# A change to a kernel

A Trainium2 kernel in Tile for eight cores. Each change is traced through the code before it is run; then its result is given, and at the end why.

## The inputs

From the reference program:

~~~python
D_MODEL = 1024
BATCH = 1
SEQ = 512
DEPTH = 2
N_MIXERS = 2
N_A = (DEPTH + 1) // 2
N_B = DEPTH // 2
D_RNN = D_MODEL
LRU_BLOCKS = 16
LRU_BW = D_RNN // LRU_BLOCKS
LRU_CONV = 4
LRU_C = 8.0
RWKV_N = 64
RWKV_H = D_MODEL // RWKV_N
R_DECAY = 64
R_AAA = 64
R_GATE = 160
GN_EPS = 64e-5
D_FF = 3 * D_MODEL
FFN_CONV = 3
RMS_EPS = 1e-6
kernel_name = 'hybrid_rglru_rwkv7_convffn'
~~~

The reference program's inputs, by name, type and shape, before any split over the cores:

~~~text
x: bfloat16 [1, 512, 1024]
lru_norm: bfloat16 [1, 1024]
lru_w_in: bfloat16 [1, 1024, 2048]
lru_b_in: bfloat16 [1, 2048]
lru_conv_w: bfloat16 [1, 4, 1024]
lru_conv_b: bfloat16 [1, 1024]
lru_gate_w: bfloat16 [1, 2, 16, 64, 64]
lru_gate_b: bfloat16 [1, 2, 16, 64]
lru_lambda: bfloat16 [1, 1024]
lru_w_out: bfloat16 [1, 1024, 1024]
lru_b_out: bfloat16 [1, 1024]
rwkv_norm: bfloat16 [1, 1024]
rwkv_mix: bfloat16 [1, 6, 1024]
rwkv_w_rkv: bfloat16 [1, 3, 1024, 1024]
rwkv_w0: bfloat16 [1, 1024]
rwkv_w1: bfloat16 [1, 1024, 64]
rwkv_w2: bfloat16 [1, 64, 1024]
rwkv_a0: bfloat16 [1, 1024]
rwkv_a1: bfloat16 [1, 1024, 64]
rwkv_a2: bfloat16 [1, 64, 1024]
rwkv_g1: bfloat16 [1, 1024, 160]
rwkv_g2: bfloat16 [1, 160, 1024]
rwkv_k_k: bfloat16 [1, 1024]
rwkv_k_a: bfloat16 [1, 1024]
rwkv_r_k: bfloat16 [1, 16, 64]
rwkv_ln_w: bfloat16 [1, 1024]
rwkv_ln_b: bfloat16 [1, 1024]
rwkv_w_out: bfloat16 [1, 1024, 1024]
ffn_norm: bfloat16 [2, 1024]
ffn_w_up: bfloat16 [2, 1024, 6144]
ffn_conv_w: bfloat16 [2, 3, 3072]
ffn_conv_b: bfloat16 [2, 3072]
ffn_w_down: bfloat16 [2, 3072, 1024]
final_norm: bfloat16 [1024]
~~~

## The kernel

This version passes the check below. Parts that the changes do not touch are left out, as marked.

~~~python
import concourse.bass as bass
from concourse import mybir
ACT = mybir.ActivationFunctionType
OP = mybir.AluOpType
BF = mybir.dt.bfloat16
F32 = mybir.dt.float32
I32 = mybir.dt.int32
CORES = ("core_a", "core_b", "hbm")
GROUPS = [list(range(8))]
AXX = mybir.AxisListType.X
T = 128
NCH = 4
SEQ = 512
# ... lines 14 to 86 stand in the diff
        "lru_conv_w": last(3), "lru_conv_b": last(2),
        "lru_gate_w": (None, None, CORES, None, None),
        "lru_gate_b": (None, None, CORES, None),
        "lru_lambda": last(2), "lru_w_out": last(3), "lru_b_out": last(2),
        "rwkv_norm": last(2), "rwkv_mix": last(3), "rwkv_w_rkv": last(4),
        "rwkv_w0": last(2), "rwkv_w2": last(3), "rwkv_a0": last(2), "rwkv_a2": last(3),
        "rwkv_g2": last(3), "rwkv_k_k": last(2), "rwkv_k_a": last(2),
        "rwkv_r_k": (None, CORES, None), "rwkv_ln_w": last(2), "rwkv_ln_b": last(2),
# ... lines 95 to 126 stand in the diff
        vraw = [lt([64, 128], BF, "vraw0"), lt([64, 128], BF, "vraw1")]
        nrow = [0, 0]
        def vrow(name, ap, n, eng, k):
            r0 = nrow[k]
            eng.dma_start(out=vraw[k][r0:r0 + n, :], in_=ap)
# ... lines 132 to 135 left out
        idf = ct([128, 128], F32, "idf")
        GP.memset(idf[:], 0.0)
        GP.affine_select(out=idf[:], in_=idf[:], compare_op=OP.not_equal, fill=1.0, base=0,
                         pattern=[[-1, 128]], channel_multiplier=1)
        ti = wt([128, 64], I32, "ti", 1)
        si = wt([128, 64], I32, "si", 1)
        GP.iota(ti[:], pattern=[[1, 64]], base=0, channel_multiplier=0)
        GP.iota(si[:], pattern=[[0, 64]], base=0, channel_multiplier=1)
        vrow("lnorm", flat("lru_norm"), 8, GP, 0)
        vrow("lam", flat("lru_lambda"), 1, GP, 0)
        vrow("cw", flat("lru_conv_w"), 4, GP, 0)
# ... lines 147 to 153 stand in the diff
        SY.dma_start(out=w_in[:, :, 128:256], in_=wi[:, :, bass.ds(pid * 128 + 1024, 128)])
        SY.dma_start(out=w_in[:, :, 0:128], in_=wi[:, :, bass.ds(pid * 128, 128)])
        gwbd = ct([128, 2, 128], BF, "gwbd")
        V.memset(gwbd[:], 0.0)
        for n in range(2):
            A.dma_start(out=gwbd[64 * n:64 * n + 64, :, 64 * n:64 * n + 64],
                        in_=ins["lru_gate_w"][0, :, n].rearrange("g c d -> c g d"))
        xo = lt([128, NCH, 128], BF, "xo")
        SY.dma_start(out=xo[:], in_=x[0, :, bass.ds(pid * 128, 128)].rearrange("(c p) d -> p c d", p=128))
        vrow("fcw", flat("ffn_conv_w"), 18, GP, 1)
        vrow("fnorm", flat("ffn_norm"), 2, GP, 1)
        vrow("rnorm", flat("rwkv_norm"), 1, GP, 1)
        vrow("mix", flat("rwkv_mix"), 6, GP, 1)
        vrow("w0", flat("rwkv_w0"), 1, GP, 1)
        vrow("a0", flat("rwkv_a0"), 1, GP, 1)
        vrow("k_k", flat("rwkv_k_k"), 1, GP, 1)
        vrow("k_a", flat("rwkv_k_a"), 1, GP, 1)
        vrow("r_k", flat("rwkv_r_k"), 1, GP, 1)
        vrow("ln_w", flat("rwkv_ln_w"), 1, GP, 1)
        vrow("ln_b", flat("rwkv_ln_b"), 1, GP, 1)
        vrow("fin", flat("final_norm"), 1, GP, 1)
        w_lo = ct([128, 8, 128], BF, "w_lo")
# ... lines 176 to 187 stand in the diff
        def load_dn(l, r):
            SY.dma_start(out=w_dn[l][:, 6 * r:6 * r + 6, :],
                         in_=ins["ffn_w_down"][l].rearrange("(r p) c -> p r c", p=128)[:, 6 * r:6 * r + 6, :])
# ... lines 191 to 195 left out
        def load_rwkv():
            SY.dma_start(out=l1w[:, :, 0:64], in_=ins["rwkv_w1"][0].rearrange("(r p) c -> p r c", p=128))
            SY.dma_start(out=l1w[:, :, 64:128], in_=ins["rwkv_a1"][0].rearrange("(r p) c -> p r c", p=128))
            SY.dma_start(out=l1w[:, :, 128:288], in_=ins["rwkv_g1"][0].rearrange("(r p) c -> p r c", p=128))
            SY.dma_start(out=l2w[0:64, 0, :], in_=ins["rwkv_w2"][0])
            SY.dma_start(out=l2w[64:128, 1, :], in_=ins["rwkv_a2"][0])
            SY.dma_start(out=l2w[:, 2, :], in_=ins["rwkv_g2"][0, 0:128])
            SY.dma_start(out=l2w[0:32, 3, :], in_=ins["rwkv_g2"][0, 128:160])
# ... lines 204 to 208 left out
        def gate_load(src):
            if not late:
                return
            kind, i = late.pop(0)
            if kind == "rkv":
                GP.tensor_copy(w_rkv[:, i, 0, 0:1], src)
                SY.dma_start(out=w_rkv[:, i], in_=ins["rwkv_w_rkv"][0, i].rearrange("(r p) c -> p r c", p=128))
            elif kind == "ro":
                GP.tensor_copy(w_ro[:, 0, 0:1], src)
                SY.dma_start(out=w_ro[:], in_=ins["rwkv_w_out"][0].rearrange("(r p) c -> p r c", p=128))
            elif kind == "up":
                GP.tensor_copy(w_up[1][:, 0, 384 * i:384 * i + 1], src)
                load_up(1, i)
            else:
                GP.tensor_copy(w_dn[1][:, 6 * i, 0:1], src)
                load_dn(1, i)
# ... lines 225 to 272 left out
        dv = ct([128, 16], F32, "dv")
        A.activation(dv[:, 2:3], vc("lam"), ACT.Abs)
        A.activation(dv[:, 3:4], dv[:, 2:3], ACT.Exp, scale=-1.0)
        A.activation(dv[:, 4:5], dv[:, 3:4], ACT.Ln, bias=1.0)
        V.tensor_scalar(dv[:, 0:2], vec[:, rows["gb"]:rows["gb"] + 2], 0.5, None, op0=OP.mult)
        V.tensor_scalar(dv[:, 5:6], vc("lam"), -1.0, 0.0, op0=OP.mult, op1=OP.max)
        V.tensor_tensor(dv[:, 6:7], dv[:, 4:5], dv[:, 5:6], OP.add)
# ... lines 280 to 291 stand in the diff
            yield v(1, 1)
            V.tensor_scalar(ii[:, 0:n], x_.bitcast(I32), 1, None, op0=OP.logical_shift_right)
            V.tensor_scalar(h[:, 0:n], x_, -0.5, None, op0=OP.mult)
            yield v(1)
            V.tensor_scalar(y[:, 0:n].bitcast(I32), ii[:, 0:n], -1, 0x5f3759df, op0=OP.mult, op1=OP.add)
            for it in range(3 if n == 1 else 2):
                if n == 1:
# ... lines 299 to 301 left out
                    V.tensor_scalar(y[:, 0:1], t[:, 0:1], 1.5, y[:, 0:1], op0=OP.add, op1=OP.mult)
                    if it == 1:
                        break
                else:
                    yield v(1)
                    V.tensor_tensor(t[:, 0:n], y[:, 0:n], y[:, 0:n], OP.mult)
                    yield v(1)
                    V.tensor_tensor(t[:, 0:n], t[:, 0:n], h[:, 0:n], OP.mult)
# ... lines 310 to 339 stand in the diff
        evh0 = [Ev() for _ in range(NCH)]
        evU = [Ev() for _ in range(2)]
        evHS = [Ev() for _ in range(2)]
        evL = [Ev() for _ in range(2)]
        evX = Ev()
        evW = Ev()
        TL = 256
# ... lines 347 to 357 stand in the diff
            V.tensor_scalar(ms[:], ss[:], 1.0 / 1024, RMS_EPS, op0=OP.mult, op1=OP.add)
# ... lines 359 to 365 stand in the diff
                c = 2 * k + i
                for hf in range(2):
                    yield ("acq", 1)
                    pt = PS([128, 4, T], BF)
# ... lines 370 to 376 stand in the diff
                    else:
                        yield a(512)
                        A.copy(dst, pt[:])
                    yield ("rel", 1)
                yield ("set", evh0[c], 200)
        def g_w():
            yield ("V", 500)
            for j in range(4):
                V.tensor_scalar(dl[:, j, :], idb[:], vc("cw", j), None, op0=OP.mult)
            yield ("V", 1000)
            for r in range(8):
                if r < 3:
                    A.activation(w_ing[:, r, :], w_in[:, r, :], ACT.Copy, scale=vc("lnorm", r))
                else:
                    V.tensor_scalar(w_ing[:, r, :], w_in[:, r, :], vc("lnorm", r), None, op0=OP.mult)
            yield ("set", evW, 100)
            yield ("acq", 1)
            px = PS([128, NCH, T], BF)
            yield p(512)
            for c in range(NCH):
                PE.transpose(px[:, c, :], xo[:, c, :], idb[:])
            yield a(512)
            A.copy(X[:], px[:])
            yield ("rel", 1)
            yield ("set", evX, 100)
        def g_lru(c):
            t0 = c * TL
            for k in (2 * c, 2 * c + 1):
                yield ("wait", evh0[k])
            yield ("wait", evW)
            yield ("acq", 2)
            pu = PS([128, 2, TL])
# ... lines 409 to 415 stand in the diff
            yield ("set", evU[c], 0)
            if c > 0:
                yield ("wait", evU[c - 1])
            yb = wt([128, TL], BF, "yb")
            yield a(TL)
            A.activation(yb[:], pu[:, 0, :], ACT.Gelu_apprx_tanh, bias=vc("b_y"))
            pc = PS([128, TL])
            yield p(4 * TL)
            for j in range(4):
                PE.matmul(pc[:], lhsT=dl[:, j, :], rhs=U[:, t0 + j:t0 + j + TL], start=j == 0, stop=j == 3)
            xr = wt([128, TL], BF, "xr")
            yield v(TL)
            V.tensor_scalar(xr[:], pc[:], vc("cb"), None, op0=OP.add)
            yield ("rel", 1)
            pgt = PS([128, 2, TL])
            yield p(2 * TL)
# ... lines 432 to 457 left out
            A.activation(sr[:], sq[:], ACT.Sqrt)
            bt = wt([128, TL], F32, "bt")
            yield v(TL)
            V.scalar_tensor_tensor(bt[:], ti_[:], 1.0, xr[:], op0=OP.add, op1=OP.mult)
            b2 = wt([128, TL], F32, "b2")
            yield v(TL)
            V.scalar_tensor_tensor(b2[:], bt[:], 0.5, sr[:, 0, :], op0=OP.mult, op1=OP.mult)
            if c > 0:
                yield ("wait", evHS[c - 1])
            yield v(2 * TL)
            V.tensor_tensor_scan(HS[:, t0:t0 + TL], sr[:, 1, :], b2[:],
                                 0.0 if c == 0 else HS[:, t0 - 1:t0], op0=OP.mult, op1=OP.add)
            yield ("set", evHS[c], 0)
            ho = wt([128, TL], BF, "ho")
            yield v(TL)
            V.tensor_tensor(ho[:], HS[:, t0:t0 + TL], yb[:], OP.mult)
# ... lines 474 to 486 stand in the diff
            GP.tensor_scalar(df[:, j, :], idb[:], vc("fcw", j), None, op0=OP.mult)
        V.tensor_scalar(dv[:, 8:9], vc("w0"), 0.5, None, op0=OP.mult)
# ... lines 489 to 496 stand in the diff
            A.activation(s[:], X[:, c, :], ACT.Square)
            yield ("acq", 1)
# ... lines 499 to 503 left out
            V.tensor_scalar(sv[:], pn[:], 128 * RMS_EPS, None, op0=OP.add)
            yield ("rel", 1)
            yield SEND
            xchg(stat[n][c][:].rearrange("p (r o) -> p r o", o=1), sv[:], repeat="R p o -> S p R o")
            yield ("set", ev, 1300)
# ... lines 509 to 528 left out
        def ffn(l, c, n, evs):
            yield ("wait", evs)
# ... lines 531 to 534 left out
            yield ("rel", 1)
            yield SEND
            allgather(hF[l][c][:], h_[:])
            e1 = Ev()
            yield ("set", e1, 2000)
            yield ("wait", e1)
            h = hF[l][c]
            yield ("acq", 3)
            pgate = PS([128, 3, T])
            pup = PS([128, 3, T])
            for f in range(3):
                yield p(8 * T)
                for r in range(8):
                    PE.matmul(pgate[:, f, :], lhsT=w_up[l][:, r, f * 128:(f + 1) * 128], rhs=h[:, r, :],
                              start=r == 0, stop=r == 7)
            yield a(384)
            A.copy(Gt[l][:, :, 2 + c * T:2 + (c + 1) * T], pgate[:])
            if l == 0:
                gate_load(Gt[0][:, 0, 2 + c * T:3 + c * T])
            yield ("set", evG[l][c], 0)
            for f in range(3):
                yield p(8 * T)
                for r in range(8):
                    PE.matmul(pup[:, f, :], lhsT=w_up[l][:, r, 384 + f * 128:384 + (f + 1) * 128], rhs=h[:, r, :],
                              start=r == 0, stop=r == 7)
            if c > 0:
                yield ("wait", evG[l][c - 1])
# ... lines 562 to 570 left out
            yield a(384)
            A.activation(ge[:], pcv[:], ACT.Gelu_apprx_tanh)
            fo = wt([128, 3, T], BF, "fo", 4)
            yield v(384)
            V.tensor_tensor(fo[:], pup[:], ge[:], OP.mult)
            yield ("rel", 3)
            yield SEND
            allgather(fhid[l][c][:].rearrange("p r f t -> p r (f t)"), fo[:].rearrange("p f t -> p (f t)"))
            e2 = Ev()
            yield ("set", e2, 3500)
            yield ("wait", e2)
            yield ("acq", 1)
            pd = PS([128, T])
            i = 0
            for r in range(8):
                yield p(3 * T)
                for f in range(3):
                    PE.matmul(pd[:], lhsT=w_dn[l][:, r * 3 + f, :], rhs=fhid[l][c][:, r, f, :], start=i == 0, stop=i == 23)
                    i += 1
            yield v(T)
            V.tensor_tensor(X[:, c, :], X[:, c, :], pd[:], OP.add)
            yield ("rel", 1)
            if l == 0:
                gate_load(X[:, c, 0:1])
        H1 = ct([128, 1 + SEQ], BF, "H1")
        GP.memset(H1[:, 0:1], 0.0)
        cs = ct([128, 1 + SEQ], F32, "cs")
        GP.memset(cs[:, 0:1], 0.0)
        lh = [ct([128, 3, 16], BF, f"lh{c}") for c in range(NCH)]
        for c in range(NCH):
            GP.memset(lh[c][:], 0.0)
        evH1 = [Ev() for _ in range(NCH)]
        evcs = [Ev() for _ in range(NCH)]
        evS = [Ev() for _ in range(NCH)]
        st = [dict() for _ in range(NCH)]
        HP = [slice(0, 64), slice(64, 128)]
        v3 = lambda ap: ap.rearrange("p (s t) -> p s t", s=2)
        def g_lora(c, ev_in, evE, evTA):
            s_ = st[c]
            t0 = c * T
            yield ("wait", ev_in)
# ... lines 612 to 633 left out
            yield ("wait", e)
# ... lines 635 to 654 left out
            if c > 0:
                yield ("wait", evcs[c - 1])
# ... lines 657 to 668 left out
            E = wt([128, 2, 65], F32, "E", 3)
            F = wt([128, 2, 64], F32, "F", 3)
# ... lines 671 to 676 left out
            yield ("set", evE, 0)
        def rwkv(c, evs):
            s_ = st[c]
            t0 = c * T
            if c == 0:
                yield ("acq", 1)
                pg = PS([128, 1])
                yield p(16)
                PE.matmul(pg[:], lhsT=l2w[:, 2, :], rhs=onesb[:, 0:1], start=True, stop=False)
                PE.matmul(pg[:], lhsT=l2w[:, 3, :], rhs=onesb[:, 0:1], start=False, stop=True)
                yield v(1)
                V.tensor_scalar(dv[:, 12:13], pg[:], 0.5, None, op0=OP.mult)
                yield ("rel", 1)
            yield ("wait", evs)
            pb_ = yield from norm_bc(1, c)
            yield v(T)
            V.scalar_tensor_tensor(H1[:, 1 + t0:1 + t0 + T], X[:, c, :], vc("rnorm"), pb_[:], op0=OP.mult, op1=OP.mult)
            yield ("rel", 1)
            yield ("set", evH1[c], 0)
            if c > 0:
                yield ("wait", evH1[c - 1])
            xx = wt([128, T], BF, "xx")
            yield v(T / 2)
            V.tensor_tensor(xx[:], H1[:, t0:t0 + T], H1[:, 1 + t0:1 + t0 + T], OP.subtract)
            lo = wt([128, 8, 3, 16], BF, "lo", 4)
            yield v(T, T, T)
            for j in range(3):
                V.scalar_tensor_tensor(lo[:, :, j, :], xx[:].rearrange("p (s t) -> p s t", s=8), vc("mix", 3 + j),
                                       H1[:, 1 + t0:1 + t0 + T].rearrange("p (s t) -> p s t", s=8),
                                       op0=OP.mult, op1=OP.add)
            yield SEND
            xchg(lin[c][:], lo[:].rearrange("p s j t -> p s (j t)"), rearrange="R p S f -> S p R f")
            ev_in, evE, evTA = Ev(), Ev(), Ev()
            yield ("set", ev_in, 1600)
            yield ("spawn", g_lora(c, ev_in, evE, evTA))
            mo = wt([128, 3, T], BF, "mo", 4)
            yield v(T, T, T)
            for j in range(3):
                V.scalar_tensor_tensor(mo[:, j, :], xx[:], vc("mix", j), H1[:, 1 + t0:1 + t0 + T], op0=OP.mult, op1=OP.add)
            yield SEND
            allgather(mixg[c][:].rearrange("p r j t -> p r (j t)"), mo[:].rearrange("p j t -> p (j t)"))
            e = Ev()
            yield ("set", e, 3500)
            yield ("wait", e)
            yield ("acq", 2)
            pr = PS([128, 3, T])
            for s in (1, 0, 2):
                yield p(8 * T)
                for r in range(8):
                    PE.matmul(pr[:, s, :], lhsT=w_rkv[:, s, r, :], rhs=mixg[c][:, r, s, :], start=r == 0, stop=r == 7)
            ksq = wt([128, T], BF, "ksq")
            yield a(T)
            A.activation(ksq[:], pr[:, 1, :], ACT.Square, scale=vc("k_k"))
            rkv = wt([128, 3, T], F32, "rkv", 3)
            yield a(384)
            A.copy(rkv[:], pr[:])
            gate_load(rkv[:, 0, 0:1])
            rr, kr, vr = rkv[:, 0, :], rkv[:, 1, :], rkv[:, 2, :]
            yield ("rel", 1)
            pn = PS([128, 2])
            yield p(16)
            PE.matmul(pn[:], lhsT=ksq[:], rhs=boc[:], start=True, stop=True)
            vv = wt([128, T], BF, "vv", 3)
            yield g(T)
            GP.tensor_copy(vv[:], vr)
# ... lines 742 to 747 left out
            V.tensor_copy(rne[:], rn[:, 0:2].unsqueeze(2).to_broadcast([128, 2, 64]))
# ... lines 749 to 755 left out
            yield ("wait", evTA)
# ... lines 757 to 761 left out
            GP.tensor_scalar(ea[:], ta[:], dv[:, 10:11], dv[:, 11:12], op0=OP.mult, op1=OP.add)
# ... lines 763 to 768 left out
            yield ("wait", evE)
            E, F = s_["E"], s_["F"]
            AR = wt([128, 2, T], BF, "AR", 3)
            bb = wt([128, T], BF, "bb", 3)
            kt = wt([128, T], BF, "kt", 3)
            yield v(T, T, T, T)
            V.tensor_tensor(v3(AR[:, 0, :]), v3(kk[:]), E[:, :, 0:64], OP.mult)
            V.tensor_tensor(v3(bb[:]), v3(nk[:]), F[:], OP.mult)
            V.tensor_tensor(v3(kt[:]), v3(kp[:]), F[:], OP.mult)
            V.tensor_tensor(v3(AR[:, 1, :]), v3(rr), E[:, :, 1:65], OP.mult)
            s_.update(AR=AR, kt=kt, bb=bb, vv=vv)
            def g_bonus(ev):
                rk = wt([128, T], BF, "rk")
                yield v(T)
                V.scalar_tensor_tensor(rk[:], rr, vc("r_k"), kp[:], op0=OP.mult, op1=OP.mult)
                yield ("acq", 1)
# ... lines 785 to 790 left out
                yield ("rel", 1)
                s_["bv"] = bv
                yield ("set", ev, 0)
            evB = Ev()
            yield ("acq", 3)
# ... lines 796 to 885 left out
            yield ("wait", evZ)
# ... lines 887 to 912 left out
            if c > 0:
                yield ("wait", evS[c - 1])
# ... lines 915 to 977 left out
            yield ("wait", evB)
# ... lines 979 to 987 left out
            yield ("wait", e)
# ... lines 989 to 996 left out
        def chunk(c):
            yield ("wait", evL_t[c // 2])
            yield ("acq", 1)
            po = PS([128, T])
            o = (c % 2) * T
            yield p(8 * T)
            for r in range(8):
                PE.matmul(po[:], lhsT=w_lo[:, r, :], rhs=hidL[c // 2][:, r, o:o + T], start=r == 0, stop=r == 7)
            yield v(T)
            V.scalar_tensor_tensor(X[:, c, :], po[:], vc("b_out"), X[:, c, :], op0=OP.add, op1=OP.add)
            yield ("rel", 1)
            e = [Ev() for _ in range(4)]
            yield from norm_send(0, c, e[0])
            yield from ffn(0, c, 0, e[0])
            yield from norm_send(1, c, e[1])
            yield from rwkv(c, e[1])
            yield from norm_send(2, c, e[2])
            yield from ffn(1, c, 2, e[2])
            yield from norm_send(3, c, e[3])
            xg = wt([128, T], BF, "xg")
            yield v(T / 2)
            V.tensor_scalar(xg[:], X[:, c, :], vc("fin"), None, op0=OP.mult)
            yield ("acq", 1)
            pt = PS([128, T], BF)
            yield p(T)
            PE.transpose(pt[:], xg[:], idb[:])
            fo = wt([128, T], BF, "fout", 4)
            yield a(T)
            A.copy(fo[:], pt[:])
            yield ("rel", 1)
            yield SEND
            allgather(fin[c][:], fo[:])
            e2 = Ev()
            yield ("set", e2, 2100)
            yield ("wait", e[3])
            y = yield from norm_rstd(3, c)
            yield ("wait", e2)
            ob = fin[c][:].rearrange("p r t -> p (r t)")
            yield v(300)
# ... lines 1036 to 1043 stand in the diff
~~~

## The check

Each version is built for the chip and then run in the instruction-level simulator with its race detector on. The run must end, and the outputs must be finite and agree with the reference within bounds. A version can fail by a data race, a semaphore race, a deadlock, NaN or inf, wrong values, a read of memory that it has not written, or a refusal by the build. The simulator fills memory that was never written with NaN and refuses most reads of bytes that still belong to an earlier tile. Tile gives a tile its slot at its first write; tiles of one tag take their slots in the order in which the code first writes them, while other ready work may be reordered; a deadlock over slots is found when the kernel is built.

## Change 1, to the kernel above

~~~diff
--- before.py
+++ after.py
@@ -14,73 +14,6 @@
 KAPPA = 0.5 * 0.6065306597126334
 RMS_EPS = 1e-6
 GN_EPS = 64e-5
-class Ev:
-    def __init__(self):
-        self.t = None
-class Weaver:
-    def __init__(self, psum=8):
-        self.free = {}
-        self.streams = []
-        self.psum = psum
-    def add(self, gen, prio, t=0.0):
-        self.streams.append([gen, prio, t, None])
-    def run(self):
-        for st in self.streams:
-            st[3] = next(st[0], None)
-        while self.streams:
-            best, bk = None, None
-            progressed = False
-            for st in list(self.streams):
-                req = st[3]
-                while req is not None:
-                    k = req[0]
-                    if k == "set":
-                        req[1].t = st[2] + req[2]
-                    elif k == "wait":
-                        if req[1].t is None:
-                            break
-                        st[2] = max(st[2], req[1].t)
-                    elif k == "acq":
-                        if self.psum < req[1]:
-                            break
-                        self.psum -= req[1]
-                    elif k == "rel":
-                        self.psum += req[1]
-                    elif k == "spawn":
-                        self.streams.append([req[1], st[1], st[2], next(req[1], None)])
-                    else:
-                        break
-                    progressed = True
-                    req = next(st[0], None)
-                st[3] = req
-                if req is None:
-                    self.streams.remove(st)
-                    progressed = True
-                    continue
-                if req[0] in ("wait", "acq"):
-                    continue
-                start = max(self.free.get(req[0], 0.0), st[2])
-                key = (start, st[1])
-                if bk is None or key < bk:
-                    best, bk = st, key
-            if progressed:
-                continue
-            assert best is not None, "weave: no runnable stream"
-            req = best[3]
-            end = bk[0] + req[1]
-            self.free[req[0]] = end
-            best[2] = end + 150.0
-            best[3] = next(best[0], None)
-def v(*ns):
-    return ("V", sum(65 + n / 0.96 for n in ns))
-def a(*ns):
-    return ("A", sum(170 + n / 1.2 for n in ns))
-def p(cols):
-    return ("P", cols * 0.5)
-def g(*ns):
-    return ("G", sum(120 + 2.0 * n for n in ns))
-STAGGER = 2000.0
-SEND = ("G", 60)
 def input_shard_spec():
     last = lambda n: tuple([None] * (n - 1) + [CORES])
     return {
@@ -95,32 +28,374 @@
         "rwkv_w_out": last(3), "ffn_norm": last(2), "ffn_conv_w": last(3),
         "ffn_conv_b": last(2), "ffn_w_down": last(3), "final_norm": last(1),
     }
+class Root:
+    def __init__(self, shape, dt, make, real=None, tag=None):
+        self.shape, self.dt, self.make, self.real, self.tag = tuple(shape), dt, make, real, tag
+        self.writes, self.reads, self.users = [], [], []
+    def get(self):
+        if self.real is None:
+            self.real = self.make()
+        return self.real
+def _split(pat):
+    out, grp = [], None
+    for tok in pat.replace("(", " ( ").replace(")", " ) ").split():
+        if tok == "(":
+            grp = []
+        elif tok == ")":
+            out.append(grp)
+            grp = None
+        elif grp is not None:
+            grp.append(tok)
+        else:
+            out.append([tok])
+    return out
+class Lz:
+    def __init__(self, root, shape, box, f, dt, raw=False):
+        self.root, self.shape, self.box, self.f, self.dt, self.raw = root, tuple(shape), box, f, dt, raw
+    def __getitem__(self, idx):
+        if not isinstance(idx, tuple):
+            idx = (idx,)
+        idx = idx + (slice(None),) * (len(self.shape) - len(idx))
+        shape, box = [], []
+        for i, n in zip(idx, self.shape):
+            if isinstance(i, slice):
+                r = range(*i.indices(n))
+                shape.append(len(r))
+                box.append((r[0], r[-1] + 1))
+            else:
+                box.append((i, i + 1))
+        return Lz(self.root, shape, tuple(box) if self.raw else self.box, lambda: self.f()[idx], self.dt)
+    def rearrange(self, pat, **kw):
+        lhs, rhs = (_split(x) for x in pat.split("->"))
+        sz = dict(kw)
+        for g_, n in zip(lhs, self.shape):
+            unk = [t for t in g_ if t not in sz]
+            k = 1
+            for t in g_:
+                k *= sz.get(t, 1)
+            if unk:
+                sz[unk[0]] = n // k
+        shape = []
+        for g_ in rhs:
+            k = 1
+            for t in g_:
+                k *= sz[t]
+            shape.append(k)
+        return Lz(self.root, shape, self.box, lambda: self.f().rearrange(pat, **kw), self.dt)
+    def unsqueeze(self, d):
+        s = list(self.shape)
+        s.insert(d, 1)
+        return Lz(self.root, s, self.box, lambda: self.f().unsqueeze(d), self.dt)
+    def to_broadcast(self, shape):
+        return Lz(self.root, shape, self.box, lambda: self.f().to_broadcast(shape), self.dt)
+    def bitcast(self, dt):
+        return Lz(self.root, self.shape, self.box, lambda: self.f().bitcast(dt), dt)
+    @property
+    def free(self):
+        n = 1
+        for s in self.shape[1:]:
+            n *= s
+        return n
+def lz_of(root):
+    return Lz(root, root.shape, tuple((0, n) for n in root.shape), root.get, root.dt, raw=True)
+def _real(x):
+    if isinstance(x, Lz):
+        return x.f()
+    return x
+def _hits(a, b):
+    return all(x[0] < y[1] and y[0] < x[1] for x, y in zip(a, b))
+def _covers(a, b):
+    return all(x[0] <= y[0] and y[1] <= x[1] for x, y in zip(a, b))
+class Node:
+    def __init__(self, eng, chunk):
+        self.eng, self.chunk = eng, chunk
+        self.calls, self.preds, self.succs = [], {}, []
+        self.cost, self.lat, self.dma, self.table = 0.0, 0.0, 0.0, None
+        self.roots = []
+        self.end = None
+        self.first_of, self.last_of = [], []
+TABLES = {"Gelu_apprx_tanh": ("G",), "Tanh": ("G", "E"), "Exp": ("E",), "Ln": ("L",), "Sqrt": ("S",)}
+class Plan:
+    def __init__(self):
+        self.nodes, self.chunk, self.merge = [], 0, None
+        self.caps = {}
+    def access(self, node, lz, write):
+        root, box = lz.root, lz.box
+        if root not in node.roots:
+            node.roots.append(root)
+            root.users.append(node)
+        for n, b in root.writes:
+            if n is not node and _hits(b, box):
+                node.preds[n] = True
+        if write:
+            for n, b in root.reads:
+                if n is not node and _hits(b, box):
+                    node.preds.setdefault(n, False)
+            root.writes = [w for w in root.writes if not _covers(box, w[1])] + [(node, box)]
+            root.reads = [w for w in root.reads if not _covers(box, w[1])]
+        else:
+            root.reads.append((node, box))
+    def record(self, eng, op, fn, args, kw):
+        outs, ins_ = [], []
+        if "out" in kw:
+            outs.append(kw["out"])
+            ins_ += list(args)
+        else:
+            outs.append(args[0])
+            ins_ += list(args[1:])
+        for k, x in kw.items():
+            if k == "accum_out":
+                outs.append(x)
+            elif k != "out":
+                ins_.append(x)
+        outs = [x for x in outs if isinstance(x, Lz)]
+        ins_ = [x for x in ins_ if isinstance(x, Lz)]
+        m = self.merge
+        if (eng == "P" and m is not None and m.eng == "P" and m is self.nodes[-1] and m.chunk == self.chunk
+                and outs[0].root is m.oroot):
+            node = m
+        else:
+            node = Node(eng, self.chunk)
+            self.nodes.append(node)
+            node.oroot = outs[0].root if outs else None
+            self.merge = node
+        for x in ins_:
+            self.access(node, x, False)
+        for x in outs:
+            self.access(node, x, True)
+        node.calls.append((fn, args, kw))
+        self.price(node, eng, op, outs, ins_, args, kw)
+        return node
+    def price(self, node, eng, op, outs, ins_, args, kw):
+        if op == "dma_start":
+            o = outs[0] if outs else None
+            src = kw["in_"]
+            if o is not None:
+                n = o.free * o.shape[0] * 2
+                node.dma = max(60.0, n / (180.0 if o.shape[-1] < 256 else 340.0))
+                node.lat = 2000.0
+            else:
+                node.dma, node.lat = 800.0, 2000.0
+            node.cost = {"S": 120.0, "A": 120.0, "G": 510.0}[eng]
+            return
+        if op == "xchg":
+            o = outs[0]
+            node.dma = o.free * o.shape[0] * o.isz / 360.0
+            node.lat, node.cost = 1250.0, 100.0
+            return
+        n = max([x.free for x in outs] + [x.free for x in ins_ if x.root.tag != "const"])
+        ptr = sum(1 for x in ins_ if x.free == 1)
+        psum = any(x.root.tag == "ps" for x in outs + ins_)
+        f32 = any(x.dt in (F32, I32) and x.free > 1 for x in outs + ins_)
+        if eng == "P":
+            rhs = kw.get("rhs")
+            cols = rhs.free if rhs is not None else args[0].free
+            four = 4 if (rhs is not None and rhs.dt == F32) else 1
+            node.cost += four * max(cols, 48) * 0.58 + 4
+        elif eng == "V":
+            if op == "tensor_tensor_scan":
+                c = 69 + 2.1 * n
+            elif op == "reciprocal":
+                c = 69 + 6.3 * n
+            elif op == "scalar_tensor_tensor":
+                c = 130 + 1.04 * n
+            elif op == "tensor_tensor":
+                c = 69 + (1.04 if f32 else 0.52) * n
+            elif op == "tensor_tensor_reduce":
+                c = 69 + 1.04 * n
+            elif op in ("bn_stats", "tensor_reduce", "bn_aggr"):
+                c = 69 + 1.04 * n
+            else:
+                c = 69 + (1.04 if psum and f32 else 0.52 if f32 else 0.26) * n + 60 * ptr
+            node.cost += c
+        elif eng == "A":
+            node.cost += 51 + 0.833 * n + 47 * ptr
+            fn = args[2] if op == "activation" else None
+            node.table = TABLES.get(getattr(fn, "name", str(fn)).split(".")[-1])
+        elif eng == "G":
+            if op == "tensor_tensor":
+                c = 141 + 1.9 * n
+            elif op == "tensor_scalar":
+                c = 315 + 0.83 * n
+            else:
+                c = 123 + 0.83 * n
+            node.cost += c
+    LATS = {"V": 128.0, "A": 150.0, "P": 10.0, "G": 100.0, "S": 20.0}
+    def lat(self, a_, b_, raw):
+        if a_.dma:
+            return 0.0
+        if a_.eng == b_.eng:
+            return self.LATS[a_.eng] if raw else 0.0
+        if b_.eng == "P":
+            return 190.0
+        return 195.0 if a_.eng != "V" else 140.0
+    def order(self):
+        nodes = self.nodes
+        for n in nodes:
+            for q in n.preds:
+                q.succs.append(n)
+            n.left = len(n.preds)
+        for n in reversed(nodes):
+            tail = 0.0
+            for s in n.succs:
+                t = s.path + self.lat(n, s, s.preds[n])
+                if t > tail:
+                    tail = t
+            n.path = n.cost + n.lat + n.dma + tail
+        roots = {}
+        for n in nodes:
+            for r in n.roots:
+                roots[id(r)] = r
+        for r in roots.values():
+            r.todo = len(r.users)
+            r.live = False
+        slots = {t: [0.0] * k for t, k in self.caps.items()}
+        free = {}
+        dma_free = 0.0
+        table = None
+        ready = [n for n in nodes if n.left == 0]
+        unfinished = {}
+        for n in nodes:
+            unfinished[n.chunk] = unfinished.get(n.chunk, 0) + 1
+        out = []
+        while ready:
+            oldest = min(c for c, k in unfinished.items() if k)
+            best, bk = None, None
+            for n in ready:
+                t = free.get(n.eng, 0.0)
+                for q, raw in n.preds.items():
+                    e = q.end + self.lat(q, n, raw)
+                    if e > t:
+                        t = e
+                need = {}
+                for r in n.roots:
+                    if not r.live and r.tag in slots:
+                        need[r.tag] = need.get(r.tag, 0) + 1
+                ok = True
+                for tg, k in need.items():
+                    av = slots[tg]
+                    keep = 0 if n.chunk <= oldest else RESERVE if tg == "ps" else 1
+                    if len(av) < k + keep:
+                        ok = False
+                        break
+                    e = sorted(av)[k - 1]
+                    if e > t:
+                        t = e
+                if not ok:
+                    continue
+                key = (round(t / SLACK), -n.path)
+                if n.eng == "A" and n.table and table not in n.table:
+                    key = (round((t + TBL) / SLACK), -n.path)
+                if bk is None or key < bk:
+                    best, bk, bt = n, key, t
+            assert best is not None, "no buffer left for any ready instruction"
+            n = best
+            ready.remove(n)
+            for r in n.roots:
+                if not r.live:
+                    r.live = True
+                    if r.tag in slots:
+                        av = slots[r.tag]
+                        av.remove(min(av))
+            c = n.cost
+            if n.eng == "A" and n.table:
+                if table not in n.table:
+                    c += 1283.0
+                    table = n.table[0]
+            free[n.eng] = bt + c
+            n.end = bt + c
+            if n.dma:
+                s = max(n.end + n.lat * 0.4, dma_free)
+                dma_free = s + n.dma
+                n.end = dma_free + n.lat * 0.6
+            n.start = bt
+            unfinished[n.chunk] -= 1
+            out.append(n)
+            for r in n.roots:
+                r.todo -= 1
+                if r.todo == 0 and r.tag in slots:
+                    slots[r.tag].append(n.end + 200.0)
+            for s in n.succs:
+                s.left -= 1
+                if s.left == 0:
+                    ready.append(s)
+        assert len(out) == len(nodes)
+        out.sort(key=lambda n: n.start)
+        return out
+    def issue(self):
+        for n in self.order():
+            for fn, args, kw in n.calls:
+                fn(*[_real(x) for x in args], **{k: _real(x) for k, x in kw.items()})
+SLACK, TBL, RESERVE = 40.0, 1283.0, 2
+class Eng:
+    def __init__(self, plan, key, real):
+        self._p, self._k, self._r = plan, key, real
+    def __getattr__(self, op):
+        fn = getattr(self._r, op)
+        return lambda *args, **kw: self._p.record(self._k, op, fn, args, kw)
+def play(gen, plan):
+    for req in gen:
+        plan.merge = None
+        if req[0] == "spawn":
+            play(req[1], plan)
+def v(*ns):
+    return ("V",)
+a = p = g = v
+SEND = ("G",)
+class Ev:
+    t = None
 def kernel(tc, ins, outs):
     nc = tc.nc
     ins = {k: v[tuple(slice(None) for _ in v.shape)] for k, v in ins.items()}
-    V, A, PE, GP, SY = nc.vector, nc.scalar, nc.tensor, nc.gpsimd, nc.sync
+    plan = Plan()
+    V, A, PE = Eng(plan, "V", nc.vector), Eng(plan, "A", nc.scalar), Eng(plan, "P", nc.tensor)
+    GP, SY = Eng(plan, "G", nc.gpsimd), Eng(plan, "S", nc.sync)
     out = outs[0]
-    pid = SY.partition_id()
+    pid = nc.sync.partition_id()
     from contextlib import ExitStack
     es = ExitStack()
     with es:
-        wv = Weaver()
         cp = es.enter_context(tc.sbuf_pool(name="const", bufs=1))
-        sp = es.enter_context(tc.sbuf_pool(name="small", bufs=4))
-        lru_es = ExitStack()
-        lp = lru_es.enter_context(tc.sbuf_pool(name="lru", bufs=2))
-        cur = [lp]
+        wp = es.enter_context(tc.sbuf_pool(name="work", bufs=1))
         pp = es.enter_context(tc.psum_pool(name="psum", bufs=8))
+        plan.caps["ps"] = 8
+        CLASSES = {64: 40, 256: 24, 520: 32, 768: 12, 1280: 14, 2048: 5}
+        for k_, n_ in CLASSES.items():
+            plan.caps[f"s{k_}"] = n_
+        def nbytes(shape, dt):
+            n = 4 if dt in (F32, I32) else 2
+            for s in shape[1:]:
+                n *= s
+            return n
         def PS(shape, dt=F32):
-            return pp.tile(shape, dt, name="ps", tag="ps")
+            return lz_of(Root(shape, dt, lambda: pp.tile(shape, dt, name="ps", tag="ps"), tag="ps"))
         def ct(shape, dt, name):
-            return cp.tile(shape, dt, name=name)
+            t = cp.tile(shape, dt, name=name)
+            return lz_of(Root(shape, dt, None, real=t, tag="const"))
         def wt(shape, dt, name, bufs=2):
-            return cur[0].tile(shape, dt, name=name, tag=name, bufs=bufs)
+            b = nbytes(shape, dt)
+            k = min(c for c in CLASSES if c >= b)
+            return lz_of(Root(shape, dt, lambda: wp.tile(shape, dt, name=name, tag=f"s{k}", bufs=CLASSES[k]), tag=f"s{k}"))
         def lt(shape, dt, name):
-            return lp.tile(shape, dt, name=name, bufs=1)
+            return wt(shape, dt, name)
+        hidL = [ct([128, 8, 256], BF, f"hidL{c}") for c in range(2)]
+        stat = [[ct([128, 8], F32, f"stat{n}_{c}") for c in range(NCH)] for n in range(4)]
+        hF = [[ct([128, 8, T], BF, f"hF{l}_{c}") for c in range(NCH)] for l in range(2)]
+        big = [ct([128, 8, 3, T], BF, f"big{c}") for c in range(NCH)]
+        fhid = [big, big]
+        mixg = big
+        lin = [ct([128, 8, 48], BF, f"lin{c}") for c in range(NCH)]
+        lall = [ct([128, 8, 48], BF, f"lall{c}") for c in range(NCH)]
+        rhid = [ct([128, 8, T], BF, f"rhid{c}") for c in range(NCH)]
+        fin = hF[0]
+        w_up = [ct([128, 8, 768], BF, f"w_up{l}") for l in range(2)]
+        w_dn = [ct([128, 24, 128], BF, f"w_dn{l}") for l in range(2)]
+        l1w = ct([128, 8, 288], BF, "l1w")
+        w_rkv = ct([128, 3, 8, 128], BF, "w_rkv")
+        l2w = ct([128, 4, 128], BF, "l2w")
+        w_ro = ct([128, 8, 128], BF, "w_ro")
         x = ins["x"]
-        xt = [lt([128, 1024], BF, f"xt{c}") for c in range(NCH)]
+        xt = [hF[1][c].rearrange("p r t -> p (r t)") for c in range(NCH)]
         for c in range(NCH):
             (SY if c % 2 == 0 else A).dma_start(out=xt[c][:], in_=x[0, c * T:(c + 1) * T, :])
         rows = {}
@@ -147,7 +422,7 @@
         vrow("cb", flat("lru_conv_b"), 1, GP, 0)
         vrow("gb", flat("lru_gate_b"), 2, GP, 0)
         vrow("b_out", flat("lru_b_out"), 1, GP, 0)
-        w_in = lt([128, 8, 256], BF, "w_in")
+        w_in = w_up[1][:, :, 0:256]
         wi = ins["lru_w_in"][0].rearrange("(r p) c -> p r c", p=128)
         vrow("b_y", flat("lru_b_in")[bass.ds(pid, 1), :], 1, SY, 0)
         vrow("b_x", flat("lru_b_in")[bass.ds(pid + 8, 1), :], 1, SY, 0)
@@ -176,12 +451,6 @@
         SY.dma_start(out=w_lo[:], in_=ins["lru_w_out"][0].rearrange("(r p) c -> p r c", p=128))
         fcb = ct([1, 6 * 128], BF, "fcb")
         A.dma_start(out=fcb[:], in_=ins["ffn_conv_b"].flatten().rearrange("(o p) -> o p", o=1))
-        w_up = [ct([128, 8, 768], BF, f"w_up{l}") for l in range(2)]
-        w_dn = [ct([128, 24, 128], BF, f"w_dn{l}") for l in range(2)]
-        l1w = ct([128, 8, 288], BF, "l1w")
-        w_rkv = ct([128, 3, 8, 128], BF, "w_rkv")
-        l2w = ct([128, 4, 128], BF, "l2w")
-        w_ro = ct([128, 8, 128], BF, "w_ro")
         def load_up(l, h):
             src = ins["ffn_w_up"][l].rearrange("(r p) c -> p r c", p=128)
             SY.dma_start(out=w_up[l][:, :, 384 * h:384 * h + 384], in_=src[:, :, bass.ds(pid * 384 + 3072 * h, 384)])
@@ -280,12 +549,12 @@
         V.tensor_scalar(dv[:, 7:8], dv[:, 6:7], 4.0, None, op0=OP.mult)
         sp4 = dv[:, 7:8]
         dl = ct([128, 4, 128], BF, "dl")
-        w_ing = lt([128, 8, 256], BF, "w_ing")
+        w_ing = w_up[1][:, :, 256:512]
         def rsq_seed(x_, n):
-            h = sp.tile([128, 4], F32, name="rq_h")
-            y = sp.tile([128, 4], F32, name="rq_y")
-            t = sp.tile([128, 4], F32, name="rq_t")
-            ii = sp.tile([128, 4], I32, name="rq_i")
+            h = wt([128, 4], F32, "rq_h")
+            y = wt([128, 4], F32, "rq_y")
+            t = wt([128, 4], F32, "rq_t")
+            ii = wt([128, 4], I32, "rq_i")
             return h, y, t, ii
         def rsqrt(x_, n):
             h, y, t, ii = rsq_seed(x_, n)
@@ -310,30 +579,23 @@
                     yield v(1)
                     V.scalar_tensor_tensor(y[:, 0:n], t[:, 0:n], 1.5, y[:, 0:n], op0=OP.add, op1=OP.mult)
             return y
-        hidL = [ct([128, 8, 256], BF, f"hidL{c}") for c in range(2)]
-        stat = [[ct([128, 8], F32, f"stat{n}_{c}") for c in range(NCH)] for n in range(4)]
-        hF = [[ct([128, 8, T], BF, f"hF{l}_{c}") for c in range(NCH)] for l in range(2)]
-        big = [ct([128, 8, 3, T], BF, f"big{c}") for c in range(NCH)]
-        fhid = [big, big]
-        mixg = big
-        lin = [ct([128, 8, 48], BF, f"lin{c}") for c in range(NCH)]
-        lall = [ct([128, 8, 48], BF, f"lall{c}") for c in range(NCH)]
-        rhid = [ct([128, 8, T], BF, f"rhid{c}") for c in range(NCH)]
-        fin = hF[0]
         allbufs = (hidL + [b for s in stat for b in s] + [b for s in hF for b in s]
                    + big + lin + lall + rhid)
-        cc = es.enter_context(tc.collective(replica_groups=GROUPS, shared_outs=[b[:] for b in allbufs],
+        cc = es.enter_context(tc.collective(replica_groups=GROUPS, shared_outs=[b.root.real[:] for b in allbufs],
                                             sems=len(allbufs) + 3 * NCH))
         semi = [0]
-        def xchg(dst, src, **kw):
+        def send(dst, src, pat, how):
             s = cc.sems[semi[0]]
             semi[0] += 1
-            inc = cc.remote_dma_broadcast_einops(dst, src, remote_sem=s, **kw)
+            inc = cc.remote_dma_broadcast_einops(dst, src, remote_sem=s, **{how: pat})
             cc.wait_inc(s, inc, acquire=[dst])
+        def xchg(dst, src, **kw):
+            how, pat = next(iter(kw.items()))
+            dst.isz = 4 if dst.dt == F32 else 2
+            plan.record("G", "xchg", send, (dst, src, pat, how), {})
         def allgather(dst, src):
             xchg(dst, src, repeat="R p f -> S p R f")
         X = ct([128, NCH, T], F32, "X")
-        h0 = lt([128, 8, SEQ], BF, "h0")
         U = ct([128, 3 + SEQ], BF, "U")
         V.memset(U[:, 0:3], 0.0)
         HS = ct([128, SEQ], F32, "HS")
@@ -347,11 +609,10 @@
         def g_x0(k):
             ss = wt([128, 2], F32, "ss0", 2)
             yield a(1024)
-            junk = wt([128, 1024], BF, "junk", 1)
+            junk = rhid[k][:].rearrange("p r t -> p (r t)")
             A.activation(junk[:], xt[2 * k][:], ACT.Square, accum_out=ss[:, 0:1])
-            junk = wt([128, 1024], BF, "junk2", 1)
             yield v(1024)
-            V.tensor_tensor_reduce(junk[:], xt[2 * k + 1][:], xt[2 * k + 1][:], 1.0, 0.0, op0=OP.mult, op1=OP.add,
+            V.tensor_tensor_reduce(rhid[2 + k][:].rearrange("p r t -> p (r t)"), xt[2 * k + 1][:], xt[2 * k + 1][:], 1.0, 0.0, op0=OP.mult, op1=OP.add,
                                    accum_out=ss[:, 1:2])
             ms = wt([128, 2], F32, "ms0", 2)
             yield v(1)
@@ -359,7 +620,7 @@
             y = yield from rsqrt(ms[:], 2)
             xs = []
             for i in range(2):
-                xs.append(wt([128, 1024], BF, "xs0"))
+                xs.append(rhid[2 * i + k][:].rearrange("p r t -> p (r t)"))
                 yield v(300)
                 V.tensor_scalar(xs[i][:], xt[2 * k + i][:], y[:, i:i + 1], None, op0=OP.mult)
             for i in range(2):
@@ -370,7 +631,7 @@
                     yield p(512)
                     for r in range(4):
                         PE.transpose(pt[:, r, :], xs[i][:, (4 * hf + r) * 128:(4 * hf + r + 1) * 128], idb[:])
-                    dst = h0[:, 4 * hf:4 * hf + 4, c * T:(c + 1) * T]
+                    dst = big[2 + c // 2][:, 4 * hf:4 * hf + 4, c % 2, :]
                     if hf:
                         yield v(512)
                         V.tensor_copy(dst, pt[:])
@@ -409,7 +670,7 @@
             for j in (1, 0):
                 yield p(8 * TL)
                 for r in range(8):
-                    PE.matmul(pu[:, j, :], lhsT=w_ing[:, r, j * 128:(j + 1) * 128], rhs=h0[:, r, t0:t0 + TL],
+                    PE.matmul(pu[:, j, :], lhsT=w_ing[:, r, j * 128:(j + 1) * 128], rhs=big[2 + c][:, r, 0:2, :],
                               start=r == 0, stop=r == 7)
             yield v(TL)
             V.tensor_scalar(U[:, 3 + t0:3 + t0 + TL], pu[:, 1, :], vc("b_x"), None, op0=OP.add)
@@ -474,13 +735,11 @@
             yield SEND
             allgather(hidL[c][:], ho[:])
             yield ("set", evL[c], 2700)
-        w1 = Weaver()
         for k in range(2):
-            w1.add(g_x0(k), k)
-        w1.add(g_w(), 5)
-        for c in range(2):
-            w1.add(g_lru(c), 10 + c)
-        w1.run()
+            play(g_x0(k), plan)
+            if k == 0:
+                play(g_w(), plan)
+            play(g_lru(k), plan)
         vec_load(1)
         df = ct([128, 18, 128], BF, "df")
         for j in range(18):
@@ -489,8 +748,6 @@
         V.tensor_scalar(dv[:, 9:10], vc("a0"), 0.5, None, op0=OP.mult)
         V.tensor_scalar(dv[:, 10:11], vc("k_a"), 0.5, None, op0=OP.mult)
         V.tensor_scalar(dv[:, 11:12], vc("k_a"), -0.5, 1.0, op0=OP.mult, op1=OP.add)
-        lru_es.close()
-        cur[0] = es.enter_context(tc.sbuf_pool(name="work", bufs=2, reuse_waits="tile"))
         def norm_send(n, c, ev):
             s = wt([128, T], BF, "nsq", 4)
             yield a(T)
@@ -1036,8 +1293,9 @@
             V.tensor_scalar(ob, ob, y[:, 0:1], 32.0, op0=OP.mult, op1=OP.mult)
             SY.dma_start(out=out[0, c * T:(c + 1) * T, :], in_=ob)
         evL_t = [Ev(), Ev()]
-        evL_t[0].t = 0.0
-        evL_t[1].t = 6000.0
         for c in range(NCH):
-            wv.add(chunk(c), c, c * STAGGER)
-        wv.run()
+            plan.chunk = c
+            play(chunk(c), plan)
+        ET = mybir.EngineType
+        with tc.manual_schedule(engines={ET.PE, ET.Activation, ET.DVE, ET.Pool, ET.SP}):
+            plan.issue()
~~~

### Trace

1. Hunks in order.
- `Ev`/`Weaver` and pricing helpers removed.
- `Root`, `Lz`, `Node`, `Plan`, `Eng`, `play` added: engine calls are recorded, sorted and issued later.
- Pools: `small`, `lru` and reusing `work` replaced by one `work` pool with tags `s64`, `s256`, `s520`, `s768`, `s1280`, `s2048`. PSUM tag `ps` keeps 8.
- Shared buffers and weights allocated early.
- `xt` moves to `hF[1]`, `w_in` to `w_up[1][:, :, 0:256]`, `w_ing` to `w_up[1][:, :, 256:512]`.
- Scratch of `rsq_seed` moves to `wt`. `xchg` is recorded as one Pool node that sends and waits.
- `junk` and `xs` move to `rhid`, `h0` to `big[2]` and `big[3]`.
- Prelude order becomes x0(0), w, lru(0), x0(1), lru(1). Chunks are played 0 to 3. `plan.issue()` runs under `manual_schedule`.

2. Does deferral lose a value? `Lz.__getitem__` closes over its own `idx` and `rearrange` over its own `pat`; both are per-call locals. `PS` and `wt` lambdas close over call arguments. `record` stores args, and `_real` resolves them at issue. No loop variable leaks.

3. Are dependencies found? Take `w_in[:, :, 128:256]`. The first index made a box (0:128, 0:8, 0:256) and `raw=False`, so later slices keep the larger box: conservative. `dv[:, 2:3]` is exact. `accum_out` is counted as an output; `scale=vc(...)` and the scan's initial `HS[:, t0 - 1:t0]` as inputs. A write drops only fully covered reads, after taking edges to them. RAW, WAR and WAW all survive the sort.

4. Does sorting by `n.start` break topology? `bt` is at least each predecessor's `end`, which exceeds its start because costs are positive. The issue order is therefore topological. A merged PE node takes new predecessors only while `m is self.nodes[-1]`, so no cycle forms.

5. Does the emitted order exceed real slots? A taker's start is at least the freed time, `n.end + 200.0`. The last user scheduled might not be the last to start: an Activation node penalised by `TBL` can be chosen late with an early start. Its charged cost includes 1283 as well, so the freed time lies past the other reader's start. Real tiles are created in `get()` at first use, in that same order. Live tiles stay within 8 banks and within each class count, and every wait points backwards in one total order.

6. Can `order()` run out and hit its assertion? Younger chunks must leave 2 banks; the oldest may take all. In `ffn` the oldest needs `pgate`, freed after its copy to `Gt`, then `pup` with `pcv`: two at once. `sr` (2*256*4 = 2048 B) and `rkv` (1536 B) use the 5-slot class, where younger chunks leave one. The widest `rwkv` section is left out, so this is not closed fully; printed demand fits.

7. Is SBUF large enough? Constants in bytes: `hidL` 8192, `stat` 512, `hF` 16384, `big` 24576, `lin`+`lall` 6144, `rhid` 8192, `w_up` 24576, `w_dn` 12288, `l1w` 4608, `w_rkv` 6144, `l2w`+`w_ro` 3072, `X` 2048, `U`+`HS` 3078, `H1`+`cs` 3078, `df`+`dl` 5632, `idf`+`gwbd` 1024, `w_lo`+`fcb` 3584. They come to about 133 KB. `lh` and a `Gt` of about 6 KB make about 140 KB. Classes, before padding: 2560+6144+16640+9216+17920+10240 = 62720. The visible total is near 203 KB against about 212,800 bytes usable. Masks and `vec` are left out, so the total cannot be formed; several KB remain.

8. `xt` in `hF[1][c]`: can a peer overwrite it early? A peer sends `hF[1][c]` only after receiving every core's statistics for chunk c. Those follow `X[:, c]`, hence `hidL[c // 2]`, hence the local transposes of `xs`, which follow both reads of `xt[c]`. Ordered by data.

9. `h0` in `big[2]` holds chunks 0 and 1: `big[2 + c // 2]` with c = 0, 1 at `c % 2` = 0, 1. Chunks 2 and 3 fill `big[3]`. `g_lru(0)` reads `big[2][:, r, 0:2, :]`, 256 columns; `g_lru(1)` reads `big[3]`. The first remote write to `big[2]` is `fhid[0][2]`. Its sender needs `Gt` of chunk 1 (`evG[l][c - 1]`), made from every core's `hF[0][1]`, which follows `hidL[0]`. That send follows `ho`, thus `yb`, thus the j = 0 matmul as well. `big[3]` is guarded by `hidL[1]` similarly.

10. `rhid`: for k = 0, `junk` and `xs` use 0 and 2; for k = 1 they use 1 and 3. `xs[0]` of k = 1 is chunk 2's data in `rhid[1]`, while peers write `rhid[1]` for chunk 1. No data path of chunk 1 needs chunk 2's transposes. What orders it? The transposes sit on PE. Chunk 1's `pr` and FFN matmuls are far later in the plan, many microseconds beyond the prelude, and the Trainium skill's TensorE page says matmuls complete in program order. The local results that peers require before that send come from those later matmuls. The order is kept by the schedule rather than by data. `rhid[2]` holds chunk 1's data, and chunk 2 waits on chunk 1's state.

11. Weights: `w_in` and `w_ing` are read in the prelude. `load_up(1, i)` overwrites 0:384 and 384:768; the boxes hit both aliases, so `gate_load`'s copy and the DMA wait for them. Initial contents of `late` are left out.

12. Semaphores: `semi` advances at issue, identically on all cores because the plan is deterministic. Sends: 2+16+8+8+4+4+4+4+4 = 54; available 42+12 = 54. Each is used once. Every core sends before its wait in one common order, so no cycle arises.

13. Spawning: `play(req[1], plan)` records the whole child at once. `g_lora` reads `lin[c]`, already sent, and sets `s_["E"]` before the parent reads it. `g_bonus` reads `rr` and `kp`, already recorded. The child behind `evZ` is left out.

14. PSUM groups: the j = 1 and j = 0 groups of `pu` are each complete within one node, so swapping is harmless; `pd` is split over eight nodes on one box and stays chained. Could the 3-D `rhs` be refused? It has 256 contiguous elements per partition, matching `pu[:, j, :]`; legal for the engine, though a strict shape comparison in the builder is not visible.

15. Weighing: no printed line yields a certain fault. Residual risks are the assertion over slots, unseen space, split groups in omitted PSUM code, and `rhid[1]`. The riskiest new access is the chunk-2 transpose from `rhid[1]`, closed by PE program order ahead of the chunk-1 matmuls. The forecast is a pass.

Verdict before the run: it passes the check (chance of passing: 66 in 100).

### Result

The version read memory that it had not written, or went out of bounds.

~~~text
concourse.bass_interp.WorkerFailure: Worker process crashed during simulation: 1 (exit code 1), 2 (exit code 1), 3 (exit code 1), 4 (exit code 1), 5 (exit code 1), 6 (exit code 1), 7 (exit code 1), 8 (exit code 1)
Worker 1 raised RuntimeError: Attempt to read data for sbuf tensor w_rkv_152 (id: 53) accessed memory that's uninitialized
(The other workers' errors are in this exception's `raised`, and on stderr.)
~~~

## Trying a fix

The message says that a read of `w_rkv` met bytes never written; 152 and 53 only identify the tensor. `gate_load` records one load per call. Formerly the `Weaver` interleaved chunks. Now `play(chunk(c), plan)` records chunk 0 whole: `ffn(0, 0, ...)` calls `gate_load` twice, then `rwkv` records matmuls over all three parts of `w_rkv` before its own call. Likely a third part is still in `late`; a write recorded after a read gives `access` only a WAR edge, holding the DMA behind the matmul. `w_ro`, `w_up[1]` and `w_dn[1]` likely share the slip: three printed calls per chunk cannot cover ten pieces. A repair must record every late load before chunk 0 reads it. Emptying `late` at the first call does so whatever its order, and keeps the gate.

~~~diff
--- before.py
+++ after.py
@@ -492,4 +492,5 @@
                 GP.tensor_copy(w_dn[1][:, 6 * i, 0:1], src)
                 load_dn(1, i)
+            gate_load(src)
         idb = ct([128, 128], BF, "idb")
         V.tensor_copy(idb[:], idf[:])
~~~

The first call, after chunk 0's gate copy, records all late loads, so the later matmuls gain RAW edges to their DMAs. The boxes of `w_in` and `w_ing` still order the overwrite of `w_up[1]` after the prelude. No tile or semaphore slot is added. The schedule shifts, so the assertion over slots could fire, and later code, above all the reuse of `rhid[1]` ordered only by the schedule, was not reached in the failed run. A pass is somewhat more likely than not. Chance of passing: 72 in 100.

The patched version passed the check.

The pass confirms that with `late` emptied at the first call every late load precedes its readers. That cures the fault, though no chip ran the patched version. Given up is the staging: every gate now hangs on chunk 0's first `Gt[0]` copy, and later calls do nothing. Further calls inside chunk 0, before each reader, could keep it. The "ten pieces" rest partly on left-out lines. "Likely" is too weak for `w_rkv`: two printed pops cannot load three slices.

## Why change 1 failed

`Plan.access` takes dependencies from recording order, so a load protects a read only if its `late.pop(0)` was recorded first. The kernel before the change kept this through the weave, in which other chunks' calls also popped `late` ahead of chunk 0's `pr` matmuls. A chip would be harmed too: the code issues the matmul ahead of the load, so it multiplies by leftover bytes (not run).

The trace in hindsight. Step 11 failed. It checked that `load_up(1, i)` waits for readers of `w_in` and `w_ing`, then stopped at "Initial contents of `late` are left out". It never asked whether each load is recorded before its consumer. For `w_rkv` no list was needed. The later uses had the same flaw: only three printed pops fall in chunk 0, so `w_dn[1]`, with four parts, could not be whole before `ffn(1, 0, ...)`.

Step 3's "RAW, WAR and WAW all survive" holds only relative to recording order, and recording order is what changed. Step 1 noted that chunks are played 0 to 3 without drawing this consequence.

Step 10's closure by PE program order was also unproved: `out.sort` decides whether the chunk-2 transposes precede chunk 1's matmuls, and "far later in the plan" was not computed. The patched version keeps that aliasing.

Step 5 was incomplete: it weighed only a node delayed by `TBL`. A node held back by `keep` can also be chosen late with an early start, and then its `n.end + 200.0` need not lie past the start of another user of the same tile. The pass shows only that the patched plan could be built and run.

Steps 1 and 12 treat `cc.wait_inc` as a wait that the Pool node performs. As called here it only declares that the semaphore will gain a count, and this core's later accesses to `dst` wait for it. Step 12's count of 54 sends against 54 semaphores stands, but its argument about a wait after each send does not describe the code. Step 15's "no printed line yields a certain fault" was false as well.

To carry over. When interleaved streams become sequential recording and dependencies are taken from recording order, check that every deferred load is recorded before its first consumer. Fewer pops of the shared queue than slices that only it loads prove a fault; where the pops are enough, the order of the queue must also be right.
